# A change to a kernel

A Trainium2 kernel in Tile for eight cores. Each change is traced through the code before it is run; then its result is given, and at the end why.

## The inputs

From the reference program:

~~~python
D_MODEL = 1024
BATCH = 1
SEQ = 1024
DEPTH = 1
N_MIXERS = 3
NORM_EPS = 1e-6
POOL_WINDOWS = (2, 4, 8, 16)
POOL_GROUPS = len(POOL_WINDOWS)
POOL_CH = D_MODEL // POOL_GROUPS
SCONV_WIDTH = 3
SSM_EXPAND = 2
SSM_D_INNER = SSM_EXPAND * D_MODEL
SSM_HEAD_DIM = 64
SSM_HEADS = SSM_D_INNER // SSM_HEAD_DIM
SSM_GROUPS = 4
SSM_STATE = 128
SSM_CONV_WIDTH = 4
SSM_CHUNK = 128
SSM_CONV_DIM = SSM_D_INNER + 2 * SSM_GROUPS * SSM_STATE
SSM_IN_DIM = SSM_D_INNER + SSM_CONV_DIM + SSM_HEADS
MOE_GROUPS = 4
MOE_EXPERTS_PER_GROUP = 8
MOE_EXPERTS = MOE_GROUPS * MOE_EXPERTS_PER_GROUP
MOE_TOP_K = 2
MOE_D_FF = 512
MOE_BLOCK = 128
N_POOL_LAYERS = len(range(0, DEPTH, N_MIXERS))
N_SCONV_LAYERS = len(range(1, DEPTH, N_MIXERS))
N_SSM_LAYERS = len(range(2, DEPTH, N_MIXERS))
kernel_name = "hybrid_pool_conv_ssd_hmoe"
~~~

The reference program's inputs, by name, type and shape, before any split over the cores:

~~~text
x: bfloat16 [1, 1024, 1024]
norm_mix: bfloat16 [1, 1024]
norm_ffn: bfloat16 [1, 1024]
norm_final: bfloat16 [1024]
pool_w: bfloat16 [1, 4, 256, 256]
pool_scale: bfloat16 [1, 1024]
sconv_in_w: bfloat16 [0, 1024, 3072]
sconv_taps: bfloat16 [0, 3, 1024]
sconv_out_w: bfloat16 [0, 1024, 1024]
ssm_in_w: bfloat16 [0, 1024, 5152]
ssm_conv_w: bfloat16 [0, 4, 3072]
ssm_conv_b: bfloat16 [0, 3072]
ssm_dt_bias: bfloat16 [0, 32]
ssm_a_log: bfloat16 [0, 32]
ssm_d: bfloat16 [0, 32]
ssm_norm_w: bfloat16 [0, 2048]
ssm_out_w: bfloat16 [0, 2048, 1024]
router_group_w: bfloat16 [1, 1024, 4]
router_group_b: bfloat16 [1, 4]
router_expert_w: bfloat16 [1, 1024, 32]
router_expert_b: bfloat16 [1, 32]
expert_w_gu: bfloat16 [1, 32, 1024, 1024]
expert_w_down: bfloat16 [1, 32, 512, 1024]
~~~

## The kernel

This version passes the check below.

~~~python
import numpy as np
from concourse import mybir
import concourse.bass as bass
from concourse.libnrt import CoreAddress, get_dma_mask_from_physical, logical_to_physical_core_id
BF = mybir.dt.bfloat16
F16 = mybir.dt.float16
F32 = mybir.dt.float32
I32 = mybir.dt.int32
AF = mybir.ActivationFunctionType
OP = mybir.AluOpType
AX = mybir.AxisListType
ALL = [list(range(8))]
EPS = 1e-6
WINDOWS = (2, 4, 8, 16)
CAP = 48
NT = 3
COLS = ((0, 384), (384, 384), (768, 256))
FW = 1032
def input_shard_spec():
    return {}
def pool_tables():
    tab = np.zeros((8, 144, 4, 128), np.float32)
    for core in range(8):
        for g, win in enumerate(WINDOWS):
            for t in range(128):
                pos = core * 128 + t
                cnt = min(pos + 1, win)
                for s in range(t - win + 1, t + 1):
                    if pos - t + s < 0:
                        continue
                    tab[core, s if s >= 0 else 128 + 16 + s, g, t] += 1.0 / cnt
                tab[core, t, g, t] -= 1.0
    return tab.reshape(8, 144, 512)
def half_tables():
    p = np.arange(128)
    ident = np.eye(128)
    tri = (p[:, None] <= p[None, :]).astype(np.float64)
    iota = np.broadcast_to(p[None, :] + 1, (128, 128))
    block = (p[:, None] // 16 == np.arange(32)[None, :] // 4).astype(np.float64)
    return np.concatenate([ident, tri, iota, block], 1).astype(np.float16)
def kernel(tc, ins, outs):
    nc = tc.nc
    V, S, G, T, Y = nc.vector, nc.scalar, nc.gpsimd, nc.tensor, nc.sync
    x_in, wgu_in, wdn_in = ins["x"], ins["expert_w_gu"], ins["expert_w_down"]
    ptab = nc.inline_tensor(pool_tables(), name="ptab")
    htab = nc.inline_tensor(half_tables(), name="htab")
    with (
        tc.sbuf_pool(name="sb", bufs=1) as sb,
        tc.sbuf_pool(name="sb2", bufs=2) as sb2,
        tc.psum_pool(name="ps", bufs=4) as ps,
    ):
        turn = [0]
        def bank(tag=None):
            turn[0] += 1
            t = ps.tile([128, 512], F32, name="acc", tag=tag or ("pa", "pb")[turn[0] % 2])
            return t
        def small(name, shape, dt=F32, tag=None):
            return sb.tile([128] + shape, dt, name=name, tag=tag or name)
        xh, ones, phr = small("xh", [1024], BF), small("ones", [128], BF), small("phr", [2, 512], BF)
        V.memset(xh[:], 0.0)
        V.memset(ones[:], 1.0)
        V.memset(phr[:], 0.0)
        eps = small("eps", [1])
        V.memset(eps[:], EPS)
        nhalf, zero = small("nhalf", [1]), small("zero", [512], BF)
        xhT = small("xhT", [8, 128], BF)
        hc, wr = small("hc", [416], F16), small("wr", [8, 36], BF)
        S.dma_start(out=hc[:], in_=htab[:, :])
        ident, tri, iota = hc[:, 0:128], hc[:, 128:256], hc[:, 256:384]
        block = hc[:, 384:416]
        S.dma_start(out=wr[:, :, 4:36], in_=ins["router_expert_w"][0].rearrange("(o p) e -> p o e", p=128))
        S.dma_start(out=wr[:, :, 0:4], in_=ins["router_group_w"][0].rearrange("(o p) e -> p o e", p=128))
        vt = sb.tile([24, 128], BF, name="vt")
        for k, nm in enumerate(("norm_mix", "pool_scale", "norm_ffn")):
            G.dma_start(out=vt[8 * k:8 * k + 8, :], in_=ins[nm][0].rearrange("(o p) -> o p", p=128))
        nfr = sb.tile([1, 1024], BF, name="nfr")
        G.dma_start(out=nfr[:], in_=ins["norm_final"].rearrange("(a d) -> a d", a=1))
        G.memset(nhalf[:], -0.5)
        G.memset(xhT[:], 0.0)
        G.memset(zero[:], 0.0)
        x, pw, pm = small("x", [1024], BF), small("pw", [4, 2, 256], BF), small("pm", [512])
        ph = sb.tile([16, 512], F32, name="ph")
        psB, nfinB = small("psB", [1024], BF), small("nfinB", [1024], BF)
        bB = small("bB", [36], BF)
        loads = tc.manual_schedule(engines={mybir.EngineType.SP})
        loads.__enter__()
        pid = Y.partition_id()
        Y.dma_start(out=x[:], in_=x_in[0, bass.ds(pid * 128, 128), :])
        Y.dma_start(out=xh[0:16], in_=x_in[0, bass.ds((pid * 128 + 1008) % 1024, 16), :])
        Y.dma_start(out=pw[:], in_=ins["pool_w"][0].rearrange("g (o p) d -> p g o d", p=128))
        Y.dma_start(out=pm[:], in_=ptab[bass.ds(pid, 1), 0:128, :].rearrange("a p f -> (a p) f"))
        Y.dma_start(out=ph[:], in_=ptab[bass.ds(pid, 1), 128:144, :].rearrange("a p f -> (a p) f"))
        Y.dma_start(out=psB[:], in_=ins["pool_scale"][0:1, :].to_broadcast([128, 1024]))
        Y.dma_start(out=bB[:, 0:4], in_=ins["router_group_b"][0:1, :].to_broadcast([128, 4]))
        Y.dma_start(out=bB[:, 4:36], in_=ins["router_expert_b"][0:1, :].to_broadcast([128, 32]))
        gu = {}
        gu0 = small("gu0", [2, 4, 1024], BF)
        def expert(w, e):
            return w[0, bass.ds(pid * 4 + e, 1)].rearrange("a r c -> (a r) c")
        def load_gu(e, h):
            t = gu0[:, h] if e == 0 else small(f"gu{e}{h}", [4, 1024], BF)
            gu[e, h] = t
            load_part(e, h, 0)
            if e != 2 or h != 0:
                load_part(e, h, 1)
        def load_part(e, h, q):
            Y.dma_start(out=gu[e, h][:, 2 * q:2 * q + 2, :], in_=expert(wgu_in, e).rearrange("(o p) f -> p o f", p=128)
                        [:, 4 * h + 2 * q:4 * h + 2 * q + 2, :])
        load_gu(0, 0)
        load_gu(0, 1)
        load_gu(1, 0)
        load_gu(1, 1)
        load_gu(2, 0)
        loads.__exit__(None, None, None)
        def rstd_of(ssqs, name, n=128):
            ms = small(name + "_ms", [1])
            r = small(name, [1])
            V.tensor_scalar(ms[:n], ssqs[0][:n], 1.0 / 1024, EPS, OP.mult, OP.add)
            for s in ssqs[1:]:
                V.scalar_tensor_tensor(ms[:n], s[:n], 1.0 / 1024, ms[:n], OP.mult, OP.add)
            G.tensor_tensor(r[:n], ms[:n], nhalf[:n], OP.pow)
            return r
        junk, junk2, junkh = small("junk", [512], BF), small("junk2", [512], BF), sb.tile([16, 1024], BF, name="junkh")
        in_order = tc.manual_schedule(engines={mybir.EngineType.PE, mybir.EngineType.DVE, mybir.EngineType.Activation})
        in_order.__enter__()
        warm = bank()
        def keep_busy(n, to=None):
            for _ in range(n):
                T.matmul(warm[:, 0:128] if to is None else to, ones[:], ones[:], start=True, stop=True)
        keep_busy(27)
        ssq1 = [small("ssq1a", [1]), small("ssq1b", [1])]
        ssqh = small("ssqh", [1])
        S.activation(junk[:], x[:, 0:512], AF.Square, accum_out=ssq1[0][:])
        V.scalar_tensor_tensor(junk2[:], x[:, 512:1024], 1.0, x[:, 512:1024], OP.mult, OP.mult, accum_out=ssq1[1][:])
        r1 = rstd_of(ssq1, "r1")
        S.activation(junkh[:], xh[0:16], AF.Square, accum_out=ssqh[0:16])
        xT = small("xT", [8, 128], BF)
        px = [bank(), bank(), bank()]
        for h in range(2):
            for o in range(4):
                c = 512 * h + 128 * o
                T.matmul(px[h][:, 128 * o:128 * o + 128], x[:, c:c + 128], ident, start=True, stop=True)
        for o in range(8):
            T.matmul(px[2][:, 16 * o:16 * o + 16], xh[0:16, 128 * o:128 * o + 128], ident[0:16, 0:16],
                     start=True, stop=True)
        V.tensor_copy(xT[:, 0:4, :].rearrange("p o t -> p (o t)"), px[0][:])
        S.copy(xT[:, 4:8, :].rearrange("p o t -> p (o t)"), px[1][:])
        rh = rstd_of([ssqh], "rh", 16)
        V.tensor_copy(xhT[:, :, 0:16], px[2][:, 0:128].rearrange("p (o t) -> p o t", o=8))
        pwT = small("pwT", [4, 2, 256], BF)
        def transpose_pw(g):
            pt = bank()
            for kd in range(2):
                for kc in range(2):
                    c = 256 * kd + 128 * kc
                    T.matmul(pt[:, c:c + 128], pw[:, g, kc, 128 * kd:128 * kd + 128], ident, start=True, stop=True)
            S.copy(pwT[:, g].rearrange("p k c -> p (k c)"), pt[:])
        transpose_pw(0)
        transpose_pw(1)
        pt = bank()
        T.matmul(pt[:, 0:24], vt[:], ident[0:24, 0:24], start=True, stop=True)
        vec = small("vec", [24])
        V.tensor_copy(vec[:], pt[:, 0:24])
        transpose_pw(2)
        transpose_pw(3)
        pmr = small("pmr", [2, 512], BF)
        V.tensor_scalar(pmr[:, 0], pm[:], r1[:], None, OP.mult)
        V.tensor_scalar(phr[0:16, 0], ph[:], rh[0:16], None, OP.mult)
        def col(k):
            return vec[:, 8 * k:8 * k + 8].unsqueeze(2).to_broadcast([128, 8, 36])
        w1f, wpf, w2f = small("w1f", [8, 36]), small("wpf", [8, 36]), small("w2f", [8, 36])
        w1, wp, w2 = small("w1", [2, 8, 36], BF), small("wp", [2, 8, 36], BF), small("w2", [2, 8, 36], BF)
        def split(src, t):
            V.tensor_copy(t[:, 0], src[:])
            V.tensor_tensor(t[:, 1], src[:], t[:, 0], OP.subtract)
        V.tensor_tensor(w1f[:], wr[:], col(2), OP.mult)
        V.tensor_tensor(wpf[:], w1f[:], col(1), OP.mult)
        split(wpf, wp)
        G.tensor_scalar(pm[:], pm[:], r1[:], None, OP.mult)
        G.tensor_tensor(pmr[:, 1], pm[:], pmr[:, 0], OP.subtract)
        G.tensor_scalar(ph[:], ph[:], rh[0:16], None, OP.mult)
        G.tensor_tensor(phr[0:16, 1], ph[:], phr[0:16, 0], OP.subtract)
        pp_ = [bank(), bank()]
        for h in range(2):
            for o in range(4):
                c, g = 512 * h + 128 * o, 2 * h + o // 2
                T.matmul(pp_[h][:, 128 * o:128 * o + 128], x[:, c:c + 128], pmr[:, 0, 128 * g:128 * g + 128],
                         start=True, stop=False)
                T.matmul(pp_[h][:, 128 * o:128 * o + 128], xh[:, c:c + 128], phr[:, 0, 128 * g:128 * g + 128],
                         start=False, stop=True)
        pTs, pws = small("pTs", [8, 128], BF), small("pws", [8, 256], BF)
        for o in range(8):
            S.mul(pTs[:, o, :], pp_[o // 4][:, 128 * (o % 4):128 * (o % 4) + 128], vec[:, o:o + 1])
        def scaled_pw(h):
            V.tensor_tensor(pws[:, 4 * h:4 * h + 4, :].rearrange("p (g o) d -> p g o d", o=2), pw[:, 2 * h:2 * h + 2],
                            psB[:, 512 * h:512 * h + 512].rearrange("p (g d) -> p g d", g=2).unsqueeze(2)
                            .to_broadcast([128, 2, 2, 256]), OP.mult)
        scaled_pw(0)
        scaled_pw(1)
        pt = bank()
        for o in range(8):
            g, kc = o // 2, o % 2
            for a, kd in ((0, 0), (0, 1), (1, 0), (1, 1)):
                T.matmul(pt[:, 36 * o:36 * o + 36], pwT[:, g, kd, 128 * kc:128 * kc + 128],
                         wp[:, a, 2 * g + kd, :], start=kd + a == 0, stop=kd + a == 2)
        V.tensor_tensor(w2f[:], pt[:, 0:288].rearrange("p (o e) -> p o e", o=8), col(0), OP.mult)
        split(w2f, w2)
        split(w1f, w1)
        x1p = [bank(), bank()]
        ssq2 = [small("ssq2a", [1]), small("ssq2b", [1])]
        def mix(h):
            for g in range(2):
                c = 512 * h + 256 * g
                T.matmul(x1p[h][:, 256 * g:256 * g + 256], ident, x[:, c:c + 256], start=True, stop=False)
                for k in range(2):
                    o = 4 * h + 2 * g + k
                    T.matmul(x1p[h][:, 256 * g:256 * g + 256], pTs[:, o, :], pws[:, o, :], start=False, stop=k == 1)
            S.activation(junk[:], x1p[h][:], AF.Square, accum_out=ssq2[h][:])
        mix(0)
        pz = bank()
        for b, lhs in enumerate((xT, xhT)):
            for g in range(4):
                c = 144 * b + 36 * g
                for k in range(2):
                    o = 2 * g + k
                    for a in range(2):
                        T.matmul(pz[:, c:c + 36], lhs[:, o, :], w2[:, a, o, :], start=k + a == 0, stop=k + a == 2)
        mix(1)
        z = small("z", [2, 2, 4, 36], BF)
        zf = z[:].rearrange("p a b g e -> p a (b g e)")
        V.tensor_copy(zf[:, 0], pz[:, 0:288])
        V.tensor_tensor(zf[:, 1], pz[:, 0:288], zf[:, 0], OP.subtract)
        r2 = rstd_of(ssq2, "r2")
        h2 = small("h2", [1024], BF)
        for h in range(2):
            S.mul(h2[:, 512 * h:512 * h + 512], x1p[h][:], r2[:])
        pl = bank()
        for o in range(8):
            for a in range(2):
                T.matmul(pl[:, 0:36], xT[:, o, :], w1[:, a, o, :], start=o + a == 0, stop=False)
        for a, c in ((0, 0), (1, 0), (0, 1)):
            for g in range(4):
                T.matmul(pl[:, 0:36], pmr[:, a, 128 * g:128 * g + 128], z[:, c, 0, g, :], start=False, stop=False)
                T.matmul(pl[:, 0:36], phr[:, a, 128 * g:128 * g + 128], z[:, c, 1, g, :],
                         start=False, stop=c == 1 and g == 3)
        keep_busy(28)
        lg = small("lg", [36])
        V.scalar_tensor_tensor(lg[:], pl[:, 0:36], r2[:], bB[:], OP.mult, OP.add)
        gmx, pen, lgm, top = small("gmx", [1]), small("pen", [4]), small("lgm", [4, 8]), small("top", [8])
        ngm, eg, sg = small("ngm", [1]), small("eg", [4]), small("sg", [1])
        nm1, ex, den = small("nm1", [1]), small("ex", [32]), small("den", [1])
        lgf = lgm[:].rearrange("p g e -> p (g e)")
        V.tensor_reduce(gmx[:], lg[:, 0:4], AX.X, OP.max)
        V.tensor_scalar(pen[:], lg[:, 0:4], gmx[:], -1e30, OP.is_lt, OP.mult)
        G.tensor_scalar(ngm[:], gmx[:], -1.0, None, OP.mult)
        V.tensor_tensor(lgm[:], lg[:, 4:36].rearrange("p (g e) -> p g e", g=4),
                        pen[:].unsqueeze(2).to_broadcast([128, 4, 8]), OP.add)
        S.activation(eg[:], lg[:, 0:4], AF.Exp, bias=ngm[:], accum_out=sg[:])
        V.max(top[:], lgf)
        hf = small("hf", [8])
        V.tensor_reduce(hf[:], lgf.rearrange("p (c e) -> p c e", c=8), AX.X, OP.max)
        G.tensor_scalar(nm1[:], top[:, 0:1], -1.0, None, OP.mult)
        use = small("use", [8], BF)
        us = use[:]
        V.tensor_scalar(us, hf[:], top[:, 1:2], None, OP.is_ge)
        pq = bank()
        T.matmul(pq[:, 0:8], tri, us, start=True, stop=True)
        keep_busy(10)
        S.activation(ex[:], lgf, AF.Exp, bias=nm1[:])
        x1 = small("x1", [1024])
        for h in range(2):
            S.copy(x1[:, 512 * h:512 * h + 512], x1p[h][:])
        q1 = small("q1", [8])
        V.tensor_tensor(q1[:], pq[:, 0:8], us, OP.mult)
        ohr = small("ohr", [NT, 8, 16], BF)
        ohf = [ohr[:, j].rearrange("p s a -> p (s a)") for j in range(NT)]
        def one_hot_rows(j):
            V.tensor_tensor(ohr[:, j], iota[:, 16 * j:16 * j + 16].unsqueeze(1).to_broadcast([128, 8, 16]),
                            q1[:].unsqueeze(2).to_broadcast([128, 8, 16]), OP.is_equal)
        hs, rv = small("hs", [NT, FW], BF), small("rv", [NT, FW], BF)
        G.memset(hs[:, :, 1028:FW], 0.0)
        gm = small("gm", [NT, 8, 4], F32, "gu21")
        g32 = small("g32", [4, 8], BF)
        def rows(j, h, copy):
            pc = bank()
            T.matmul(pc[:], ohf[j], h2[:, 512 * h:512 * h + 512], start=True, stop=True)
            copy(hs[:, j, 512 * h:512 * h + 512], pc[:])
        one_hot_rows(0)
        one_hot_rows(1)
        rows(0, 0, S.copy)
        V.scalar_tensor_tensor(ex[:], lgf, top[:, 1:2], ex[:], OP.is_ge, OP.mult, accum_out=den[:])
        one_hot_rows(2)
        G.tensor_tensor(den[:], den[:], sg[:], OP.mult)
        rows(0, 1, V.tensor_copy)
        rows(1, 0, S.copy)
        V.reciprocal(den[:], den[:])
        V.tensor_scalar(g32[:].rearrange("p g e -> p (g e)"), ex[:], den[:], None, OP.mult)
        rows(1, 1, V.tensor_copy)
        rows(2, 0, S.copy)
        rows(2, 1, S.copy)
        pg = bank()
        for j in range(NT):
            T.matmul(pg[:, 32 * j:32 * j + 32], ohf[j], g32[:].rearrange("p g e -> p (g e)"), start=True, stop=True)
        V.tensor_tensor(gm[:].rearrange("p j s e -> p j (s e)"), pg[:, 0:32 * NT].rearrange("p (j c) -> p j c", j=NT),
                        block.unsqueeze(1).to_broadcast([128, NT, 32]), OP.mult)
        with nc.allow_low_precision("one nonzero term"):
            V.tensor_reduce(hs[:, :, 1024:1028], gm[:].rearrange("p j s e -> p j e s"), AX.X, OP.add)
        lost, over, bad = small("lost", [1]), small("over", [2], BF), small("bad", [1], I32)
        V.tensor_reduce(lost[:], q1[:], AX.X, OP.max)
        V.tensor_scalar(over[:, 0:1], lost[:], float(CAP), None, OP.is_gt)
        with tc.collective(replica_groups=ALL, shared_outs=[rv[:]], sems=NT) as cc:
            for j in range(NT):
                inc = cc.remote_dma_broadcast_einops(rv[:, j, :], hs[:, j, :], remote_sem=cc.sems[j],
                                                     rearrange="R (S a) d -> S (R a) d")
            for j in range(NT):
                cc.wait_inc(cc.sems[j], inc, acquire=[rv[:, j, :]])
        x1h, x1l = small("x1h", [1024], BF), small("x1l", [1024], BF)
        def split_x1():
            G.tensor_copy(x1h[:], x1[:])
            G.tensor_tensor(x1l[:], x1[:], x1h[:], OP.subtract)
        split_x1()
        loads = tc.manual_schedule(engines={mybir.EngineType.SP})
        loads.__enter__()
        load_gu(2, 1)
        load_part(2, 0, 1)
        load_gu(3, 0)
        load_gu(3, 1)
        dn = []
        for c, (c0, w) in enumerate(COLS):
            dn.append(small(f"dn{c}", [4, 4, w], BF))
            for e in range(4):
                Y.dma_start(out=dn[c][:, e], in_=expert(wdn_in, e).rearrange("(k p) d -> p k d", p=128)[:, :, c0:c0 + w])
        loads.__exit__(None, None, None)
        for h in range(2):
            pt = bank()
            T.matmul(pt[:], ones[0:1, :], nfr[:, 512 * h:512 * h + 512], start=True, stop=True)
            S.copy(nfinB[:, 512 * h:512 * h + 512], pt[:])
        cmb = small("cmb", [NT, 128], BF)
        pcm = bank()
        for j in range(NT):
            T.matmul(pcm[:, 128 * j:128 * j + 128], ohf[j], ident, start=True, stop=True)
        S.copy(cmb[:].rearrange("p j t -> p (j t)"), pcm[:, 0:NT * 128])
        gate, mask = small("gate", [NT, 4]), small("mask", [NT, 4], BF)
        V.tensor_scalar(mask[:], rv[:, :, 1024:1028], 0.0, None, OP.is_gt)
        V.tensor_copy(gate[:], rv[:, :, 1024:1028])
        mf = mask[:].rearrange("p i e -> p (i e)")
        pgat = [bank("pa") for _ in range(4)]
        pgu = [bank("pb") for _ in range(3)]
        for b in range(4):
            (S.copy if b % 2 else V.tensor_copy)(pgat[b][:], zero[:])
        for b in range(3):
            (V.tensor_copy if b % 2 else S.copy)(pgu[b][:], zero[:])
        S.activation(junk[:, 0:1], hs[:, NT - 1, 512:513], AF.Silu)
        pp = bank("pb")
        keep_busy(27, pp[:, 128:256])
        T.matmul(pp[:, 0:4 * NT], tri, mf, start=True, stop=False)
        for i in range(NT - 1):
            T.matmul(pp[:, 4 * i + 4:4 * NT], ones[:],
                     mask[:, i:i + 1, :].to_broadcast([128, NT - 1 - i, 4]), start=False, stop=i == NT - 2)
        for i in range(NT):
            T.matmul(pp[:, 16:20], ones[:], mask[:, i, :], start=i == 0, stop=i == NT - 1)
        keep_busy(12, pgu[2][:, 0:128])
        in_order.__exit__(None, None, None)
        cnt = small("cnt", [4], I32)
        V.tensor_scalar(cnt[:], pp[:, 16:20], 8.0, 128.0, OP.max, OP.min)
        full = small("full", [1])
        V.tensor_reduce(full[:], pp[:, 16:20], AX.X, OP.max)
        sl = small("sl", [NT, 4])
        V.tensor_tensor(sl[:].rearrange("p i e -> p (i e)"), pp[:, 0:4 * NT], mf, OP.mult)
        shape = []
        def load_shape(e):
            n = nc.values_load(cnt[0:1, e:e + 1], engines=[mybir.EngineType.PE], min_val=8, max_val=128,
                               skip_runtime_bounds_check_because="clamped to 8..128 when it was written")
            r = T.shape_register(e)
            T.move_shape([r], [[(1, n)]])
            shape.append(r)
        OHs, OHg = small("OHs", [NT, 4, 128], BF), small("OHg", [NT, 4, 128], BF)
        pgu.append(bank("pb"))
        S.copy(pgu[3][:], zero[:])
        M = small("M", [4, NT, 128], BF)
        act = small("act", [4, 4, 128], BF, "hs")
        def gather(e):
            load_shape(e)
            for i in range(NT):
                V.tensor_scalar(OHs[:, i, e, :], iota, sl[:, i, e:e + 1], None, OP.is_equal)
            hsel = sb2.tile([128, 8, 128], BF, name="hsel")
            for b in range(2):
                pb = pgat[2 * (e % 2) + b]
                for o in range(4):
                    for i in range(NT):
                        c = 128 * (4 * b + o)
                        T.matmul(pb[:, 128 * o:128 * o + 128].shape_from_register(shape[e]), rv[:, i, c:c + 128],
                                 OHs[:, i, e, :].shape_from_register(shape[e]), start=i == 0, stop=i == NT - 1)
                if b:
                    for o in range(4):
                        S.mul(hsel[:, 4 + o, :], pb[:, 128 * o:128 * o + 128], vec[:, 20 + o:21 + o])
                else:
                    V.tensor_tensor(hsel[:, 0:4, :], pb[:].rearrange("p (o s) -> p o s", o=4),
                                    vec[:, 16:20].unsqueeze(2).to_broadcast([128, 4, 128]), OP.mult)
            return hsel
        def gate_up(e, hsel):
            pg_, pu_ = pgu[2 * (e % 2):2 * (e % 2) + 2]
            for pb, f0 in ((pg_, 0), (pu_, 4)):
                for f in range(4):
                    for o in range(8):
                        T.matmul(pb[:, 128 * f:128 * f + 128].shape_from_register(shape[e]),
                                 gu[e, o // 4][:, o % 4, 128 * (f0 + f):128 * (f0 + f) + 128],
                                 hsel[:, o, :].shape_from_register(shape[e]), start=o == 0, stop=o == 7)
            sig = sb2.tile([128, 512], F32, name="sig")
            S.activation(sig[:], pg_[:], AF.Silu)
            V.tensor_tensor(act[:, e].rearrange("p k s -> p (k s)"), sig[:], pu_[:], OP.mult)
        hsel = gather(0)
        for e in range(4):
            nxt = gather(e + 1) if e < 3 else None
            gate_up(e, hsel)
            hsel = nxt
        for i in range(NT):
            for e in range(4):
                V.tensor_scalar(OHg[:, i, e, :], iota, sl[:, i, e:e + 1], gate[:, i, e:e + 1], OP.is_equal, OP.mult)
        for e in range(4):
            pM = bank()
            for i in range(NT):
                T.matmul(pM[:, 128 * i:128 * i + 128], OHg[:, i, e, :], ident, start=True, stop=True)
            (S.copy if e % 2 else V.tensor_copy)(M[:, e].rearrange("p j r -> p (j r)"), pM[:, 0:128 * NT])
        W0 = COLS[2][0]
        ev = [small("ev0", [8, W0], BF, "gu0"), small("ev1", [8, 1024 - W0], BF, "gu10")]
        rall = small("rall", [8, 1])
        G.memset(ev[0][:], 0.0)
        G.memset(ev[1][:], 0.0)
        G.memset(rall[:], 0.0)
        pads = (8, 0, 0)
        sbk = [small(f"sbk{c}", [NT, w + pads[c]], BF, ("OHs", "pw", "pmr")[c]) for c, (_, w) in enumerate(COLS)]
        rb = [small(f"rb{c}", [NT, w + pads[c]], BF, ("pwT", "pws", "phr")[c]) for c, (_, w) in enumerate(COLS)]
        W00 = COLS[0][1]
        G.memset(sbk[0][:, :, W00:W00 + 8], 0.0)
        G.tensor_scalar(sbk[0][:, 0, W00:W00 + 1], full[:], 128.0, None, OP.is_gt)
        ssq3 = [small(f"ssq3{c}", [1]) for c in range(3)]
        S.activation(junk[:, 0:1], act[:, 3, 3, 127:128], AF.Sqrt, bias=eps[:], scale=0.0)
        def down(c, between=None):
            w = COLS[c][1]
            ysl = [small(f"y{c}{e}", [w], BF) for e in range(4)]
            for e in range(4):
                py = bank()
                for k in range(4):
                    T.matmul(py[:, 0:w], act[:, e, k, :], dn[c][:, e, k, :], start=k == 0, stop=k == 3)
                (S.copy if e % 2 else V.tensor_copy)(ysl[e][:], py[:, 0:w])
            if between:
                between()
            for j in range(NT):
                po = bank()
                for e in range(4):
                    T.matmul(po[:, 0:w], M[:, e, j, :], ysl[e][:], start=e == 0, stop=e == 3)
                (V.tensor_copy if j % 2 else S.copy)(sbk[c][:, j, 0:w], po[:, 0:w])
        def residual(c):
            c0, w = COLS[c]
            for k, part in enumerate((x1h, x1l)):
                T.matmul(pf[c][:, 0:w], ident, part[:, c0:c0 + w], start=k == 0, stop=False)
            for j in range(NT):
                T.matmul(pf[c][:, 0:w], cmb[:, j, :], rb[c][:, j, 0:w], start=False, stop=j == NT - 1)
            S.activation(junk[:, 0:w], pf[c][:, 0:w], AF.Square, accum_out=ssq3[c][:])
            if c < 2:
                V.tensor_tensor(mine[0][:, c0:c0 + w], pf[c][:, 0:w], nfinB[:, c0:c0 + w], OP.mult)
        def to_rank0(cc, sends, waits):
            for arm in tc.SwitchCoreId([mybir.EngineType.Pool]):
                me = arm.logical % 8
                base = arm.logical - me
                tgt = logical_to_physical_core_id(base, arm.node_id_4)
                ta = CoreAddress.from_physical(tgt)
                for dst, src, sem in sends:
                    cc.remote_dma(dst[:, me, :], src[:], remote_sem=sem, pid=ta.pnc, routing_id=ta.rid,
                                  dma_engine_mask=get_dma_mask_from_physical(arm.pa.phys, tgt))
                if me == 0:
                    tot = sum(bin(get_dma_mask_from_physical(logical_to_physical_core_id(base + r, arm.node_id_4),
                                                             tgt)).count("1") for r in range(8))
                    for dst, sem in waits:
                        cc.wait_inc(sem, tot, acquire=[dst[:]])
        def dense():
            V.memset(cmb[:], 0.0)
            h2T = small("h2T", [8, 128], BF, "gu30")
            for h in range(2):
                pt = bank()
                for o in range(4):
                    c = 512 * h + 128 * o
                    T.matmul(pt[:, 128 * o:128 * o + 128], h2[:, c:c + 128], ident, start=True, stop=True)
                V.tensor_tensor(h2T[:, 4 * h:4 * h + 4, :], pt[:].rearrange("p (o t) -> p o t", o=4),
                                vec[:, 16 + 4 * h:20 + 4 * h].unsqueeze(2).to_broadcast([128, 4, 128]), OP.mult)
            wg = [small(f"wg{h}", [4, 1024], BF, ("gu11", "gu20")[h]) for h in range(2)]
            wd = small("wd", [4, 1024], BF, "gu21")
            ad, num, gs = small("ad", [4, 128], BF), small("num", [1]), small("gs", [1])
            gsel = small("gsel", [32])
            V.memset(num[:], 1.0)
            with tc.For_i(0, 32, 1) as i:
                wi = wgu_in[0, bass.ds(i, 1)].rearrange("a r c -> (a r) c").rearrange("(o p) f -> p o f", p=128)
                for h in range(2):
                    Y.dma_start(out=wg[h][:], in_=wi[:, 4 * h:4 * h + 4, :])
                Y.dma_start(out=wd[:], in_=wdn_in[0, bass.ds(i, 1)].rearrange("a r c -> (a r) c")
                            .rearrange("(k p) d -> p k d", p=128))
                pab = [bank(), bank()]
                for f in range(8):
                    for o in range(8):
                        T.matmul(pab[f // 4][:, 128 * (f % 4):128 * (f % 4) + 128],
                                 wg[o // 4][:, o % 4, 128 * f:128 * f + 128], h2T[:, o, :], start=o == 0, stop=o == 7)
                sig = sb2.tile([128, 512], F32, name="sig")
                S.activation(sig[:], pab[0][:], AF.Silu)
                V.tensor_tensor(ad[:].rearrange("p k s -> p (k s)"), sig[:], pab[1][:], OP.mult)
                V.scalar_tensor_tensor(gsel[:], iota[:, 0:32], num[:], g32[:].rearrange("p g e -> p (g e)"),
                                       OP.is_equal, OP.mult, accum_out=gs[:])
                V.tensor_scalar(num[:], num[:], 1.0, None, OP.add)
                for h in range(2):
                    hs_ = slice(512 * h, 512 * h + 512)
                    py = bank()
                    for k in range(4):
                        T.matmul(py[:], ad[:, k, :], wd[:, k, hs_], start=k == 0, stop=k == 3)
                    V.scalar_tensor_tensor(x1[:, hs_], py[:], gs[:], x1[:, hs_], OP.mult, OP.add)
        mine = [small("mine0", [W0], BF), small("mine1", [1024 - W0], BF)]
        with tc.collective(replica_groups=ALL, shared_outs=[t[:] for t in rb + ev + [rall]], sems=6) as cc:
            def back(c):
                return cc.remote_dma_broadcast_einops(rb[c][:], sbk[c][:], remote_sem=cc.sems[c],
                                                      rearrange="R (S a) j d -> S (R a) j d")
            down(0)
            inc = back(0)
            down(1)
            back(1)
            tail = {mybir.EngineType.PE, mybir.EngineType.DVE, mybir.EngineType.Activation, mybir.EngineType.Pool}
            def count_lost():
                cc.wait_inc(cc.sems[0], inc, acquire=[rb[0][:]])
                V.tensor_copy(over[:, 1:2], rb[0][:, 0, W00:W00 + 1])
                pb = bank()
                for k in range(2):
                    T.matmul(pb[:, 0:1], ones[:], over[:, k:k + 1], start=k == 0, stop=k == 1)
                V.tensor_copy(bad[:], pb[:, 0:1])
            in_order = tc.manual_schedule(engines=tail)
            in_order.__enter__()
            down(2, count_lost)
            back(2)
            cc.wait_inc(cc.sems[1], inc, acquire=[rb[1][:]])
            pf = [bank(), bank()]
            residual(0)
            residual(1)
            flag = nc.values_load(bad[0:1, 0:1], min_val=0, max_val=256,
                                  skip_runtime_bounds_check_because="a count of at most 256 flags")
            in_order.__exit__(None, None, None)
            with tc.If(flag != 0):
                dense()
                split_x1()
                residual(0)
                residual(1)
                S.activation(junk[:, 0:1], eps[:], AF.Sqrt)
            to_rank0(cc, [(ev[0], mine[0], cc.sems[3])], [])
            in_order = tc.manual_schedule(engines=tail)
            in_order.__enter__()
            b3, r3 = small("b3", [1]), small("r3", [1])
            V.scalar_tensor_tensor(b3[:], ssq3[0][:], 1.0 / 1024, eps[:], OP.mult, OP.add)
            V.scalar_tensor_tensor(b3[:], ssq3[1][:], 1.0 / 1024, b3[:], OP.mult, OP.add)
            cc.wait_inc(cc.sems[2], inc, acquire=[rb[2][:]])
            pf.append(bank())
            residual(2)
            S.activation(r3[:], ssq3[2][:], AF.Sqrt, bias=b3[:], scale=1.0 / 1024)
            V.reciprocal(r3[:], r3[:])
            V.scalar_tensor_tensor(mine[1][:], pf[2][:, 0:1024 - W0], r3[:], nfinB[:, W0:1024], OP.mult, OP.mult)
            in_order.__exit__(None, None, None)
            to_rank0(cc, [(rall, r3, cc.sems[4]), (ev[1], mine[1], cc.sems[5])],
                     [(ev[0], cc.sems[3]), (rall, cc.sems[4]), (ev[1], cc.sems[5])])
        out = outs[0][0].rearrange("(r p) f -> p r f", p=128)
        Y.dma_start(out=out[:, :, W0:1024], in_=ev[1][:])
        for r in range(8):
            if r in (4, 7):
                S.mul(ev[0][:, r, :], ev[0][:, r, :], rall[:, r, :])
            else:
                V.tensor_scalar(ev[0][:, r, :], ev[0][:, r, :], rall[:, r, :], None, OP.mult)
        for r0, r1_ in ((0, 2), (2, 5), (5, 8)):
            Y.dma_start(out=out[:, r0:r1_, 0:W0], in_=ev[0][:, r0:r1_, :])
~~~

## The check

Each version is built for the chip and then run in the instruction-level simulator with its race detector on. The run must end, and the outputs must be finite and agree with the reference within bounds. A version can fail by a data race, a semaphore race, a deadlock, NaN or inf, wrong values, a read of memory that it has not written, or a refusal by the build. The simulator fills memory that was never written with NaN and refuses most reads of bytes that still belong to an earlier tile. Tile gives a tile its slot at its first write; tiles of one tag take their slots in the order in which the code first writes them, while other ready work may be reordered; a deadlock over slots is found when the kernel is built.

## Change 1, to the kernel above

~~~diff
--- before.py
+++ after.py
@@ -314,11 +314,6 @@
                                                      rearrange="R (S a) d -> S (R a) d")
             for j in range(NT):
                 cc.wait_inc(cc.sems[j], inc, acquire=[rv[:, j, :]])
-        x1h, x1l = small("x1h", [1024], BF), small("x1l", [1024], BF)
-        def split_x1():
-            G.tensor_copy(x1h[:], x1[:])
-            G.tensor_tensor(x1l[:], x1[:], x1h[:], OP.subtract)
-        split_x1()
         loads = tc.manual_schedule(engines={mybir.EngineType.SP})
         loads.__enter__()
         load_gu(2, 1)
@@ -341,9 +336,6 @@
             T.matmul(pcm[:, 128 * j:128 * j + 128], ohf[j], ident, start=True, stop=True)
         S.copy(cmb[:].rearrange("p j t -> p (j t)"), pcm[:, 0:NT * 128])
         gate, mask = small("gate", [NT, 4]), small("mask", [NT, 4], BF)
-        V.tensor_scalar(mask[:], rv[:, :, 1024:1028], 0.0, None, OP.is_gt)
-        V.tensor_copy(gate[:], rv[:, :, 1024:1028])
-        mf = mask[:].rearrange("p i e -> p (i e)")
         pgat = [bank("pa") for _ in range(4)]
         pgu = [bank("pb") for _ in range(3)]
         for b in range(4):
@@ -352,6 +344,9 @@
             (V.tensor_copy if b % 2 else S.copy)(pgu[b][:], zero[:])
         S.activation(junk[:, 0:1], hs[:, NT - 1, 512:513], AF.Silu)
         pp = bank("pb")
+        V.tensor_scalar(mask[:], rv[:, :, 1024:1028], 0.0, None, OP.is_gt)
+        V.tensor_copy(gate[:], rv[:, :, 1024:1028])
+        mf = mask[:].rearrange("p i e -> p (i e)")
         keep_busy(27, pp[:, 128:256])
         T.matmul(pp[:, 0:4 * NT], tri, mf, start=True, stop=False)
         for i in range(NT - 1):
@@ -440,26 +435,27 @@
             w = COLS[c][1]
             ysl = [small(f"y{c}{e}", [w], BF) for e in range(4)]
             for e in range(4):
-                py = bank()
+                py = bank("pa" if c == 2 else None)
                 for k in range(4):
                     T.matmul(py[:, 0:w], act[:, e, k, :], dn[c][:, e, k, :], start=k == 0, stop=k == 3)
                 (S.copy if e % 2 else V.tensor_copy)(ysl[e][:], py[:, 0:w])
             if between:
                 between()
             for j in range(NT):
-                po = bank()
+                po = bank("pa" if c == 2 else None)
                 for e in range(4):
                     T.matmul(po[:, 0:w], M[:, e, j, :], ysl[e][:], start=e == 0, stop=e == 3)
                 (V.tensor_copy if j % 2 else S.copy)(sbk[c][:, j, 0:w], po[:, 0:w])
+        def start_residual(c):
+            c0, w = COLS[c]
+            S.copy(pf[c][:, 0:w], x1[:, c0:c0 + w])
         def residual(c):
             c0, w = COLS[c]
-            for k, part in enumerate((x1h, x1l)):
-                T.matmul(pf[c][:, 0:w], ident, part[:, c0:c0 + w], start=k == 0, stop=False)
             for j in range(NT):
                 T.matmul(pf[c][:, 0:w], cmb[:, j, :], rb[c][:, j, 0:w], start=False, stop=j == NT - 1)
-            S.activation(junk[:, 0:w], pf[c][:, 0:w], AF.Square, accum_out=ssq3[c][:])
             if c < 2:
                 V.tensor_tensor(mine[0][:, c0:c0 + w], pf[c][:, 0:w], nfinB[:, c0:c0 + w], OP.mult)
+            S.activation(junk[:, 0:w], pf[c][:, 0:w], AF.Square, accum_out=ssq3[c][:])
         def to_rank0(cc, sends, waits):
             for arm in tc.SwitchCoreId([mybir.EngineType.Pool]):
                 me = arm.logical % 8
@@ -525,16 +521,18 @@
             def count_lost():
                 cc.wait_inc(cc.sems[0], inc, acquire=[rb[0][:]])
                 V.tensor_copy(over[:, 1:2], rb[0][:, 0, W00:W00 + 1])
-                pb = bank()
+                pb = bank("pa")
                 for k in range(2):
                     T.matmul(pb[:, 0:1], ones[:], over[:, k:k + 1], start=k == 0, stop=k == 1)
                 V.tensor_copy(bad[:], pb[:, 0:1])
+                for c in range(3):
+                    start_residual(c)
             in_order = tc.manual_schedule(engines=tail)
             in_order.__enter__()
+            pf = [bank("pb") for _ in COLS]
             down(2, count_lost)
             back(2)
             cc.wait_inc(cc.sems[1], inc, acquire=[rb[1][:]])
-            pf = [bank(), bank()]
             residual(0)
             residual(1)
             flag = nc.values_load(bad[0:1, 0:1], min_val=0, max_val=256,
@@ -542,7 +540,8 @@
             in_order.__exit__(None, None, None)
             with tc.If(flag != 0):
                 dense()
-                split_x1()
+                for c in range(3):
+                    start_residual(c)
                 residual(0)
                 residual(1)
                 S.activation(junk[:, 0:1], eps[:], AF.Sqrt)
@@ -553,7 +552,6 @@
             V.scalar_tensor_tensor(b3[:], ssq3[0][:], 1.0 / 1024, eps[:], OP.mult, OP.add)
             V.scalar_tensor_tensor(b3[:], ssq3[1][:], 1.0 / 1024, b3[:], OP.mult, OP.add)
             cc.wait_inc(cc.sems[2], inc, acquire=[rb[2][:]])
-            pf.append(bank())
             residual(2)
             S.activation(r3[:], ssq3[2][:], AF.Sqrt, bias=b3[:], scale=1.0 / 1024)
             V.reciprocal(r3[:], r3[:])
@@ -562,11 +560,12 @@
             to_rank0(cc, [(rall, r3, cc.sems[4]), (ev[1], mine[1], cc.sems[5])],
                      [(ev[0], cc.sems[3]), (rall, cc.sems[4]), (ev[1], cc.sems[5])])
         out = outs[0][0].rearrange("(r p) f -> p r f", p=128)
-        Y.dma_start(out=out[:, :, W0:1024], in_=ev[1][:])
         for r in range(8):
             if r in (4, 7):
                 S.mul(ev[0][:, r, :], ev[0][:, r, :], rall[:, r, :])
             else:
                 V.tensor_scalar(ev[0][:, r, :], ev[0][:, r, :], rall[:, r, :], None, OP.mult)
-        for r0, r1_ in ((0, 2), (2, 5), (5, 8)):
+        for r0, r1_ in ((0, 1), (1, 3), (3, 5), (5, 8)):
             Y.dma_start(out=out[:, r0:r1_, 0:W0], in_=ev[0][:, r0:r1_, :])
+            if r0 == 0:
+                Y.dma_start(out=out[:, :, W0:1024], in_=ev[1][:])
~~~

### Trace

1. The hunks, in order.
 - `x1h`, `x1l` and `split_x1` go. This removes two SBUF tiles of 2 KiB per partition and two GpSimd instructions.
 - The `mask`, `gate` and `mf` lines move below the zero fills of `pgat`/`pgu`, the Silu warm-up and `pp = bank("pb")`.
 - In `down`, `py` and `po` take tag "pa" when `c == 2`.
 - New `start_residual(c)`: a ScalarE copy of fp32 `x1` columns into `pf[c]`. `residual` loses its identity matmuls, so every matmul has `start=False`. Square now follows the `mine` multiply.
 - `count_lost`: its bank becomes "pa", and three `start_residual` calls are added.
 - `pf` becomes three "pb" banks made before `down(2)`; the old `[bank(), bank()]` and `pf.append` go.
 - The `If` body calls `start_residual` three times in place of `split_x1`.
 - The output stores are cut at (0,1),(1,3),(3,5),(5,8), and the `ev[1]` store moves after the first.

2. Names. Does anything still read `x1h`, `x1l` or `split_x1`? Their readers were the two `part` matmuls and the `split_x1()` call in the `If`, all removed. `x1` is written by `S.copy(x1[:, 512 * h:...], x1p[h][:])` for both halves, so columns 0..1023 exist before any `start_residual`. `pf` is a closure name bound by `pf = [bank("pb") for _ in COLS]`, before `down(2, count_lost)` calls the function. `mine` is bound above the collective.

3. Moved mask. Its readers are `sl` and the `pp` matmuls with `mf` or `mask`, all later in the text. On VectorE the in-order list now has `pgat[0]`, `pgat[2]`, `pgu[1]` fills, then the mask, which waits for `rv`. Can a fill wait for something behind the mask? The earlier "pa"/"pb" tiles end in reads such as the `cmb` copy from `pcm` and the `nfinB` copies, none needing `mask`. `pp` is the fourth "pb" tile after three `pgu`; `pgu[3]` comes after the reads of `pp`. No cycle.

4. The central question: `residual` never issues `start=True`. A matmul without it adds where the written-bit is set and overwrites where it is clear, and the Trainium skill's PSUM page says ScalarE writes leave these bits alone. So x1 survives only if the bits of columns 0:384, 0:384 and 0:256 are set by the earlier tenants of those slots, in all four quadrants.

5. Who were the tenants? After `gate_up`, the "pb" banks are left with bits only near columns 384.., because the `start` of f=3 clears the whole bank. `pM` uses `start=True` three times per bank, so its last trip (i=2) leaves only 256:384 set. Either tenant directly before `pf` would drop x1 in some columns.

6. `down(0)` and `down(1)` follow. Each calls `bank()` 4 + 3 = 7 times; 14 calls alternate, so 7 are "pb". Each such tile has one group on `[:, 0:w]` with w = 384: e or k = 0 starts, clears the bank and sets 0:384, and the rest add. The stationary operands `act[:, e, k, :]` and `M[:, e, j, :]` have 128 columns, so all four quadrants are set. A slot last held by any of these 7 tiles has precisely the bits that `pf` needs (256 is covered by 384).

7. Do other "pb" tenants come between? `down(2)` has 7 tiles, all "pa" now; `count_lost` uses "pa". The tags are first written in code order, so `pf[0..2]` are the next three "pb" tenants after the 7. With four slots passed round in turn, the last four tenants are all from the `down` calls. If the free pool were to leave one slot idle throughout 7 tiles and then hand it to `pf`, the bits would be those of `pM` or `pgu`. The order in which the pool hands out free slots is not printed; that remains open as the risk.

8. Arithmetic when the bits are set: `S.copy` puts fp32 x1 in the bank (4-byte dtype, legal for ScalarE in PSUM), then three matmuls add `cmb` times `rb[c]`, j = 0,1,2, with stop at j=2. The sum equals the old hi/lo split, with no low part lost. All 128 partitions and w columns are written before the reads.

9. Slots and deadlock. "pa" in `down(2)`: four `py`, then one bank in `count_lost`, then three `po`, over 4 slots. `py` 0..3 are released by the ysl copies before `count_lost`. The fifth tile takes a freed slot, and `bad` releases it. "pb": three `pf` need the `down(1)` tiles read out, and those reads precede. On ScalarE the three copies sit after ysl copies and before the `po` copies; they need only `x1` and free slots, so nothing behind them is awaited. VectorE's `over` copy waits for `sems[0]`, whose sends were issued by `back(0)` earlier.

10. The `If` branch. Three "pb" slots are held by `pf`; one is left for `dense`. Its `pt` tiles come one per tag. In the loop, `pab` takes one "pb" and `py` another; `py` needs `ad`, which is computed from both `pab`, so the slot is free by then. Bits in `pf[0..1]` are set by the first `residual` and in `pf[2]` by its old tenant. The reseed overwrites the data, and `cmb` is zero, so the sum is the dense x1. `pf[2]` is reseeded too, as `x1` has changed.

11. Bank access. `V.tensor_tensor` and Square both read `pf[c]`. Two engines on one bank collide by the PSUM page even when both read; both operate on one tile, and Tile serializes same-bank accesses within it. The swap alters only their order. `ssq3[0..1]` are written before `b3` reads them.

12. Output. Rows r = 0; 1,2; 3,4; 5,6,7 cover all eight. The `ev[1]` store is after the first on the same queue, with disjoint columns 768:1024. `ev[1]` is acquired by `wait_inc` inside the collective.

13. Weighing. No race, cycle, unwritten read or illegal operand appears. The riskiest access is the seeded `start=False` group in `pf[c]`; it closes on `bank("pa" if c == 2 else None)` and `bank("pa")` in `count_lost`, which keep the last seven "pb" tenants 384 columns wide. If a slot escaped that, finite wrong values would be the first failure. The forecast is a pass, with that residue.

Verdict before the run: it passes the check (chance of passing: 72 in 100).

### Result

The version deadlocked.

~~~text
concourse.bass_interp.DeadlockException: Deadlock detected!
Tile acc_1378 (needed by I-1362, BassTileLoopBlock from kernel.py::488) is waiting for a slot of tag 'pb' of pool 'ps' (bufs=4); only 3 of that tag's slots are held (by acc_1261, acc_1262, acc_1263), but this control-flow block can't start until as many are free as its body uses.
If the tiles on a line above must be live at the same time, raise bufs= for their tag or give some of them another tag.
Core 0, ins I-1460, InstTensorCopy from kernel.py::451 deadlocked waiting for instruction I-1453, InstTensorScalarPtr from kernel.py::510 to complete in instruction I-1460
Core 0, ins I-1461, InstTensorCopy from kernel.py::451 deadlocked waiting for instruction I-1459, InstTensorScalarPtr from kernel.py::510 to complete in instruction I-1461
Core 0, ins I-1463, InstMatmult from kernel.py::455 deadlocked waiting for instruction I-1460, InstTensorCopy from kernel.py::451 to complete in instruction I-1463
Core 0, ins I-1464, InstMatmult from kernel.py::455 deadlocked waiting for instruction I-1463, InstMatmult from kernel.py::455 to start in instruction I-1464
Core 0, ins I-1465, InstMatmult from kernel.py::455 deadlocked waiting for instruction I-1464, InstMatmult from kernel.py::455 to start in instruction I-1465
Core 0, ins I-1466, InstTensorTensor from kernel.py::457 deadlocked waiting for instruction I-1465, InstMatmult from kernel.py::455 to complete in instruction I-1466
Core 0, ins I-1467, InstActivation from kernel.py::458 deadlocked waiting for instruction I-1466, InstTensorTensor from kernel.py::457 to complete in instruction I-1467
Core 0, ins I-1468, InstMatmult from kernel.py:
~~~

## Trying a fix

The loop block from line 488, `tc.For_i(0, 32, 1)` in `dense`, waits for a slot of tag 'pb' for acc_1378. Of four slots, acc_1261 to acc_1263 hold three: very likely the three `pf` tiles, which `residual` reads around the branch. One slot is free. The body's `pab = [bank(), bank()]` and two `py = bank()` alternate tags, so two tiles fall on 'pb'. The block wants its slots before it starts, so a release inside the body comes too late. The line `pf = [bank("pb") for _ in COLS]` set it off: before, `pf` held one slot of each tag there. The later lines follow from the unfinished loop; the last is cut. A repair must keep `dense` off 'pb' within four 'pa' slots. Writing `py` into `pab[h]` leaves four tiles in `dense` altogether, and the seeded `pf` stays whole.

~~~diff
--- before.py
+++ after.py
@@ -475,5 +475,5 @@
             h2T = small("h2T", [8, 128], BF, "gu30")
             for h in range(2):
-                pt = bank()
+                pt = bank("pa")
                 for o in range(4):
                     c = 512 * h + 128 * o
@@ -492,5 +492,5 @@
                 Y.dma_start(out=wd[:], in_=wdn_in[0, bass.ds(i, 1)].rearrange("a r c -> (a r) c")
                             .rearrange("(k p) d -> p k d", p=128))
-                pab = [bank(), bank()]
+                pab = [bank("pa"), bank("pa")]
                 for f in range(8):
                     for o in range(8):
@@ -505,5 +505,5 @@
                 for h in range(2):
                     hs_ = slice(512 * h, 512 * h + 512)
-                    py = bank()
+                    py = pab[h]
                     for k in range(4):
                         T.matmul(py[:], ad[:, k, :], wd[:, k, hs_], start=k == 0, stop=k == 3)
~~~

The branch now needs no 'pb' slot, and two `pt` plus two `pab` fit four 'pa' slots even if none is reused; `down(2)` has read its own out. Writing `pab[h]` again follows the Silu and multiply reads, on which `ad` depends anyway, and `start=k == 0` resets the sum. The remaining risk is hidden by the deadlock: `pf` relies on written-bits of earlier tenants, so a slot with other bits would lose x1 columns and give wrong values. Chance of passing: 77 in 100.

The patched version stopped with an error in the simulator.

~~~text
concourse.bass_interp.WorkerFailure: Worker process crashed during simulation: 1 (exit code 1), 2 (exit code 1), 4 (exit code 1), 5 (exit code 1), 6 (exit code 1), 7 (exit code 1), 8 (exit code 1)
Worker 1 raised RuntimeError: I-1321: start=False matmul into acc_1261 outside an open accumulation group in that PSUM bank (none started, already stopped, or the data belongs to another group): missing start=True?
(The other workers' errors are in this exception's `raised`, and on stderr.)
~~~

### A second try, on top of the first

The slot deadlock is gone: the build passed, and a fault it hid shows. In worker 1, matmul I-1321 into acc_1261, very likely `pf[0]`, has `start=False` outside an open accumulation group. `S.copy(pf[c][:, 0:w], x1[:, c0:c0 + w])` seeds the bank from ScalarE, and `residual` has only `start=False`; earlier tenants' groups have stopped. The Trainium skill's PSUM page gives the rule: such writes set no written-bits, so a nonzero seed goes through TensorE. Step 7 left only slot order open, but relying on tenants is the fault for all three banks. The repair restores the split and puts its identity matmuls, with `start=k == 0`, in `start_residual`. `pf[2]` is seeded after the branch, ahead of its data, so that no group is left open across it and restarted.

~~~diff
--- before.py
+++ after.py
@@ -315,4 +315,9 @@
             for j in range(NT):
                 cc.wait_inc(cc.sems[j], inc, acquire=[rv[:, j, :]])
+        x1h, x1l = small("x1h", [1024], BF), small("x1l", [1024], BF)
+        def split_x1():
+            G.tensor_copy(x1h[:], x1[:])
+            G.tensor_tensor(x1l[:], x1[:], x1h[:], OP.subtract)
+        split_x1()
         loads = tc.manual_schedule(engines={mybir.EngineType.SP})
         loads.__enter__()
@@ -449,5 +454,6 @@
         def start_residual(c):
             c0, w = COLS[c]
-            S.copy(pf[c][:, 0:w], x1[:, c0:c0 + w])
+            for k, part in enumerate((x1h, x1l)):
+                T.matmul(pf[c][:, 0:w], ident, part[:, c0:c0 + w], start=k == 0, stop=False)
         def residual(c):
             c0, w = COLS[c]
@@ -526,5 +532,5 @@
                     T.matmul(pb[:, 0:1], ones[:], over[:, k:k + 1], start=k == 0, stop=k == 1)
                 V.tensor_copy(bad[:], pb[:, 0:1])
-                for c in range(3):
+                for c in range(2):
                     start_residual(c)
             in_order = tc.manual_schedule(engines=tail)
@@ -541,5 +547,6 @@
             with tc.If(flag != 0):
                 dense()
-                for c in range(3):
+                split_x1()
+                for c in range(2):
                     start_residual(c)
                 residual(0)
@@ -552,4 +559,5 @@
             V.scalar_tensor_tensor(b3[:], ssq3[0][:], 1.0 / 1024, eps[:], OP.mult, OP.add)
             V.scalar_tensor_tensor(b3[:], ssq3[1][:], 1.0 / 1024, b3[:], OP.mult, OP.add)
+            start_residual(2)
             cc.wait_inc(cc.sems[2], inc, acquire=[rb[2][:]])
             residual(2)
~~~

Each `pf` bank now opens its own group with a full-width `start=True` and closes it at the last `j`, as the passing kernel did. The two restored SBUF tiles cost 4 KiB per partition, which fitted before the change. The groups of `pf[0]` and `pf[1]` stay open while `po` matmuls run in other banks; that is the new risk, besides the early-seed order on TensorE. Slots stay within four per tag, so a pass is likely. Chance of passing: 88 in 100.

The patched version passed the check.

The run confirms that the patched version passes; it was not run on a chip. The patch cures both faults, but gives up the dropped split and the early seed of `pf[2]`. "A repair must keep `dense` off 'pb'" is too strong: seeding `pf[2]` after the branch leaves two slots there, so sharing `pab[h]` is not proven necessary. A seed may also be added after evacuation. No hunk ran alone.

## Why change 1 failed

Here the loop block, whose own PSUM tiles hold no slot yet, needs as many slots of the tag free at its start as its body uses; the message itself states this rule for it. In the kernel before the change, `pf = [bank(), bank()]` held one slot per tag, and `pf.append(bank())` came after the `If`. That left three slots of each tag for the loop.

The second rule concerns the seed. In this kernel, where no matmul is exempted from the check, the simulator takes a `start=False` matmul only inside a group that a `start=True` matmul opened in that bank and that has not stopped. Written-bits left by an earlier tile do not satisfy it. Before the change, the first identity matmul of each `residual` opened the group.

On a chip. The build stops while the instructions are being ordered, so no program exists and nothing reaches a chip.

The trace in hindsight. Step 10 went wrong. It counted correctly that "Three "pb" slots are held by `pf`; one is left for `dense`", then let `py` reuse the slot of `pab` because "the slot is free by then". That is sound as data flow inside the body, but it assumed that a loop takes slots one instruction at a time. Step 9 ended its slot audit before the `If`, and step 13's claim that no cycle appears fell with step 10; no race was reported.

Steps 4 to 7 named the missing `start=True` but judged it by written-bits alone. They left one risk open, the order of free slots, and step 13 expected "finite wrong values". The run after the first try stopped with an error instead, because no accumulation group was open for the tile. Whether the old bits would have fitted was never shown. In the patched version `start=k == 0` in `start_residual` opens each group.

To carry over. When a change keeps PSUM tiles live across a Tile control-flow block, such as a loop, whose own PSUM tiles hold no slot yet, count the tiles of each live tile's tag that its body uses against the slots left free at its entry; do not count on reuse of a slot inside the body. When a change removes the matmul that carries `start=True`, ask which matmul opens the group in that tile: bits left by earlier tenants do not open one.
